# A change to a kernel

A Trainium2 kernel in raw Bass. Each change is traced through the code before it is run; then its result is given, and at the end why.

## The inputs

From the reference program:

~~~python
D_MODEL = 1024
BATCH = 1
SEQ = 512
DEPTH = 2
HEAD_DIM = 64
N_HEADS_A = D_MODEL // (2 * HEAD_DIM)
N_KV_GROUPS = 2
HEADS_PER_GROUP = N_HEADS_A // N_KV_GROUPS
A_WIDTH = N_HEADS_A * HEAD_DIM
KV_WIDTH = N_KV_GROUPS * HEAD_DIM
ROPE_DIM = HEAD_DIM // 4
ROPE_THETA = 500000.0
CMP_BLOCK = 32
CMP_STRIDE = 16
CMP_HIDDEN = 2 * HEAD_DIM
SEL_BLOCK = 64
SEL_TOPK = 16
WINDOW = 512
Q_CHUNK = 128
N_BRANCH = 3
CONV_WIDTH = 3
B_WIDTH = D_MODEL - A_WIDTH
P_IN = A_WIDTH + 6 * KV_WIDTH + N_BRANCH * N_HEADS_A + 3 * B_WIDTH
POOL_WINDOWS = (2, 4, 8, 16)
POOL_GROUP = D_MODEL // len(POOL_WINDOWS)
D_FF = 2816
N_EVEN = (DEPTH + 1) // 2
N_ODD = DEPTH // 2
EPS = 1e-6
NEG = -1e30
kernel_name = 'hybrid_nsa_shortconv_pool_macaron'
_drawn_inputs = setup_inputs
def setup_inputs(seed: int = 0) -> dict:
    key = jax.random.key(seed)
    ks = jax.random.split(key, 20)
    f32 = jnp.float32
    def nrm(k, shape, fan_in):
        return jax.random.normal(k, shape, f32) * (fan_in ** -0.5)
    def gain(k, shape):
        return 1.0 + 0.02 * jax.random.normal(k, shape, f32)
    x = jax.random.normal(ks[0], (BATCH, SEQ, D_MODEL), f32)
    positions = jnp.broadcast_to(jnp.arange(SEQ, dtype=jnp.int32), (BATCH, SEQ))
    return {
        'x': x,
        'positions': positions,
        'ffn_norm': gain(ks[1], (DEPTH, 2, D_MODEL)),
        'ffn_w_gate': nrm(ks[2], (DEPTH, 2, D_MODEL, D_FF), D_MODEL),
        'ffn_w_up': nrm(ks[3], (DEPTH, 2, D_MODEL, D_FF), D_MODEL),
        'ffn_w_down': nrm(ks[4], (DEPTH, 2, D_FF, D_MODEL), D_FF),
        'mix_norm': gain(ks[5], (DEPTH, D_MODEL)),
        'hyb_w_in': nrm(ks[6], (N_EVEN, D_MODEL, P_IN), D_MODEL),
        'hyb_q_norm': gain(ks[7], (N_EVEN, HEAD_DIM)),
        'hyb_k_norm': gain(ks[8], (N_EVEN, N_BRANCH, HEAD_DIM)),
        'hyb_cmp_pos': 0.02 * jax.random.normal(ks[9], (N_EVEN, 2, CMP_BLOCK, HEAD_DIM), f32),
        'hyb_cmp_w1': nrm(ks[10], (N_EVEN, 2, CMP_BLOCK * HEAD_DIM, CMP_HIDDEN), CMP_BLOCK * HEAD_DIM),
        'hyb_cmp_w2': nrm(ks[11], (N_EVEN, 2, CMP_HIDDEN, HEAD_DIM), CMP_HIDDEN),
        'hyb_conv_w': nrm(ks[12], (N_EVEN, CONV_WIDTH, B_WIDTH), CONV_WIDTH),
        'hyb_w_out': nrm(ks[13], (N_EVEN, A_WIDTH + B_WIDTH, D_MODEL), A_WIDTH + B_WIDTH),
        'pool_w': nrm(ks[14], (N_ODD, len(POOL_WINDOWS), POOL_GROUP, POOL_GROUP), POOL_GROUP),
        'pool_scale': 0.5 + 0.05 * jax.random.normal(ks[15], (N_ODD, D_MODEL), f32),
    }
def setup_inputs(seed=0):
    import zlib
    import numpy as np
    out = dict(_drawn_inputs(seed))
    spreads = {}
    factors = {'ffn_norm': 3.444,
     'hyb_q_norm': 8.0,
     'hyb_k_norm': 8.0,
     'hyb_cmp_pos': 8.0,
     'pool_scale': 8.0}
    for name, (base, spread) in spreads.items():
        noise = np.random.default_rng([zlib.crc32(name.encode()), seed]).standard_normal(out[name].shape)
        drawn = base * np.exp(spread * noise) if base else spread * noise
        out[name] = jnp.asarray(drawn.astype(out[name].dtype))
    for name, factor in factors.items():
        out[name] = (out[name] * factor).astype(out[name].dtype)
    return out
~~~

## The kernel

This version passes the check below. Parts that the changes do not touch are left out, as marked.

~~~python
from contextlib import ExitStack
import numpy as np
import concourse.bass as bass
from concourse import mybir
F32 = mybir.dt.float32
F32R = mybir.dt.float32r
BF16 = mybir.dt.bfloat16
I32 = mybir.dt.int32
ALU = mybir.AluOpType
ACT = mybir.ActivationFunctionType
AX_X = mybir.AxisListType.X
P = 128
T = 512
D = 1024
KD = D // P
F = 2816
KF = F // P
KH2 = KF // 2
DH = 64
HEADS = 8
NQ = 4
NC = 31
NCP = 32
EPS = 1e-6
NEG = -1e30
TE = T + 16
# ... lines 27 to 31 left out
U_FFN = {0: 0}
U_MIX = U_FFN[0] + 2 * KF + 2 * KD
U_W1 = U_MIX + 7
U_LOOP = U_W1 + 4
# ... lines 36 to 58 stand in the diff
def tile_order(version):
    return [*range(LATE, KD - 1), *range(LATE), KD - 1] if version == 2 else [*range(KD)]
STATS = ["x0", "x1", "ks", "kw", "q0", "q1", "q2", "kc", "q3", "x2", "x3", "x4", "x5"]
AUX = ["gains", "rows", "pos", "rot_ks", "rot_kw", "t_vs", "t_vw", "t_gates", "rot_q0", "rot_q1", "rot_q2", "w2", "rot_kc",
       "t_vc", "rot_q3"]
LAST_P = 24
OUT_AFTER = ((0, 1), (2, 3), (4, 5), (6, 7))
OUT_PARTS = ((0, 2), (2, 4), (4, 6), (6, 7), (7, 8))
R_FFN, R_MIX, R_PSC, R_CONV, R_QN, R_KN, R_POS, N_ROWS = 0, 32, 48, 56, 68, 69, 72, 104
C_ID, C_ONE, C_BLK, C_ROT, C_MASK = 0, 128, 256, 384, 512
# ... lines 69 to 78 stand in the diff
    c[:, C_BLK:C_BLK + P] = (r[:, None] // DH == r[None, :] // DH)
    for d in range(P):
# ... lines 81 to 86 left out
    c[:, C_MASK:C_MASK + P] = np.where(r[None, :] > r[:, None], NEG, 0.0)
    n = np.arange(NCP)
    for q in range(NQ):
# ... lines 90 to 99 stand in the diff
    for bits in (9, 20):
        part = np.floor(rest * 2.0 ** bits) / 2.0 ** bits
# ... lines 102 to 110 left out
def build(nc, A, out):
    with ExitStack() as ctx:
        def sb(name, shape, dt=F32, where=ctx):
            return where.enter_context(nc.sbuf_tensor(name, shape, dt))
        def sem(name):
            return ctx.enter_context(nc.semaphore(name))
        consts = sb("consts", [P, N_CONST])
        ident_b = sb("ident_b", [P, P], BF16)
        ones_r = sb("ones_r", [P, P], F32R)
        mask_b = sb("mask_b", [P, P + NQ * NCP], BF16)
        cols = sb("cols", [P, N_ROWS])
        x_t = sb("x_t", [P, KD * T])
        with ExitStack() as before_output:
            xg_hi = sb("xg_hi", [P, KD * T], F32R, before_output)
        out_rows = sb("out_rows", [P, NQ, D])
        xg_lo = sb("xg_lo", [P, KD * T], F32R)
        raw = sb("raw", [P, 4, KH2 * P])
        w_hi = sb("w_hi", [P, 2, KH2 * P], F32R)
        w_lo = sb("w_lo", [P, 2, KH2 * P], F32R)
# ... lines 130 to 133 left out
        work2, sq, ss, ms = (scratch[:, i, :] for i in range(4))
        rstd = sb("rstd", [P, T])
        cos_t = sb("cos_t", [P, TE])
        sin_t = sb("sin_t", [P, TE])
# ... lines 138 to 144 stand in the diff
            x_in = sb("x_in", [P, NQ, D], F32, once)
            rows = sb("rows", [N_ROWS, P], F32, once)
            pos_i = sb("pos_i", [1, T], I32, once)
            pos_f = sb("pos_f", [1, T], F32, once)
        with ExitStack() as ffn_ctx:
            act_hi = sb("act_hi", [P, KF * T], F32R, ffn_ctx)
            act_lo = sb("act_lo", [P, KF * T], F32R, ffn_ctx)
        with ExitStack() as mix_ctx:
# ... lines 153 to 177 left out
            gate = mb("gate", [P, 2, NQ * 24])
            small = mb("small", [P, 2, 10])
# ... lines 180 to 188 stand in the diff
        ps_aux = ctx.enter_context(nc.psum_tensor("ps_aux", [P, T], F32))
        raw_landed = [sem(f"raw_landed{i}") for i in range(4)]
# ... lines 191 to 200 left out
        lo_ready = sem("lo_ready")
        unit_done = sem("unit_done")
# ... lines 203 to 205 left out
        x_ready = sem("x_ready")
        xg_hi_ready = sem("xg_hi_ready")
        xg_lo_ready = sem("xg_lo_ready")
        sq_ready = sem("sq_ready")
        ss_step = sem("ss_step")
        ss_hi_ready = sem("ss_hi_ready")
        ss_lo_ready = sem("ss_lo_ready")
        stat_done = sem("stat_done")
        ms_ready = sem("ms_ready")
        root_ready = sem("root_ready")
# ... lines 216 to 220 left out
        act_lo_ready = sem("act_lo_ready")
# ... lines 222 to 226 left out
        pair_step = sem("pair_step")
# ... lines 228 to 234 stand in the diff
        turn_ready = sem("turn_ready")
# ... lines 236 to 279 left out
        pt_lo_ready = sem("pt_lo_ready")
# ... lines 281 to 289 stand in the diff
        ident = consts[:, C_ID:C_ID + P]
        ones = consts[:, C_ONE:C_ONE + P]
        block_ones = consts[:, C_BLK:C_BLK + P]
        rot = consts[:, C_ROT:C_ROT + P]
        freq = consts[:, C_FREQ:C_FREQ + 1]
        def tile_of(tensor, d):
            return tensor[:, bass.ds(d * T, T)]
# ... lines 297 to 299 left out
        def square_of(d):
            return scratch[:, 1 - d % 2, :]
        def head_tiles(name):
            return STATS.index(name) - STATS.index("ks") + 1
        def turned_parts(slot_):
            if slot_:
                return pt_b[:, 0, :], pt_b[:, 1, :]
            return xg_hi[:, 4 * T:8 * T], xg_lo[:, 4 * T:8 * T]
        def prob_of(s):
            if s % 4 < 2:
                return prob[:, s % 4, :]
# ... lines 311 to 332 stand in the diff
            def load_x(h):
                for q in range(NQ):
                    sp.dma_start(x_in[:, q, h * T:(h + 1) * T],
                                 A["x"][0, q * P:(q + 1) * P, h * T:(h + 1) * T]).then_inc(x_landed[NQ * h + q], 16)
            def load(n, i, *parts):
                at_least(sp, lo_ready, n - 3 + 4 * i)
                for dst, src in parts:
                    sp.dma_start(dst, src).then_inc(raw_landed[n % 4], 16)
            def slot(n, blocks=KD):
                return raw[:, n % 4, 0:blocks * P].rearrange("p (k f) -> p k f", f=P)
            def blocks_of(w):
                return w.rearrange("(k p) f -> p k f", p=P)
# ... lines 345 to 354 left out
            def load_vectors():
# ... lines 356 to 362 left out
                sp.dma_start(rows[R_POS:N_ROWS, :], A["hyb_cmp_pos"].rearrange("l c (j e) d -> (l c j) (e d)", e=2)).then_inc(rows_landed, 16)
                sp.dma_start(pos_i[:, :], A["positions"]).then_inc(pos_landed, 16)
                for g in range(2):
                    sp.dma_start(w2_raw[:, :, g, :], A["hyb_cmp_w2"][0].rearrange("c h d -> h c d")).then_inc(w2_landed, 16)
            def load_ffn(ffn):
# ... lines 368 to 373 left out
                else:
# ... lines 375 to 382 stand in the diff
                load(U_MIX + u, 0, (slot(U_MIX + u), blocks_of(w_in[:, col:col + P])))
            for u in range(4):
                w1 = A["hyb_cmp_w1"][0, u // 2][(u % 2) * KD * P:(u % 2 + 1) * KD * P, :]
# ... lines 386 to 395 left out
            for d in range(KD):
                n = U_OUT + d
                w = w_out[:, d * P:(d + 1) * P]
                load(n, 0, *((slot(n)[g * DH:(g + 1) * DH, 0:4, :],
# ... lines 400 to 409 stand in the diff
                sp.dma_start(out[0, :, first * P:end * P].rearrange("(q p) f -> p q f", p=P),
                             out_rows[:, :, first * P:end * P]).then_inc(out_stored, 16)
            sp.wait_ge(out_stored, 16 * len(OUT_PARTS))
        @block.tensor
        def _(pe):
            mm = nc.tensor.matmul
            def three(bank, hi, lo, x_hi, x_lo, first, last, **kw):
                mm(bank, hi, x_hi, start=first, stop=False, **kw)
                mm(bank, hi, x_lo, start=False, stop=False, **kw)
                return mm(bank, lo, x_hi, start=False, stop=last, **kw)
            def stat(index, weights, source, cols_=T):
# ... lines 421 to 427 stand in the diff
            def first_unit():
                for place, k in enumerate(FIRST_ORDER):
# ... lines 430 to 444 left out
            def unit(n, i, bank, x_hi, x_lo, k0=0, first=True, last=True, version=None, midway=None):
                pe.wait_ge(lo_ready, n + 1 + 4 * i)
                order = range(BLOCKS[n]) if version is None else tile_order(version)
                for place, k in enumerate(order):
                    if midway and place == midway[0]:
                        midway[1]()
                    if version is not None:
                        pe.wait_ge(xg_lo_ready, KD * XG_OF[version] + place + 1)
                    last_mm = three(bank, w_hi[:, n % 2, k * P:(k + 1) * P], w_lo[:, n % 2, k * P:(k + 1) * P],
                                    tile_of(x_hi, k0 + k), tile_of(x_lo, k0 + k),
                                    first and place == 0, last and place == BLOCKS[n] - 1)
                last_mm.then_inc(unit_done, 1)
            def up(ffn, version, i, peeled):
                for u in range(4):
# ... lines 459 to 461 left out
                    if peeled and version == 0:
                        if u == 0:
                            first_unit()
# ... lines 465 to 472 stand in the diff
                            turn_rows()
                        if u == 3:
                            pe.wait_ge(aux_free, AUX.index("pos"))
                            pe.wait_ge(pos_ready, 1)
                            mm(ps_aux[:, :], ones[0:1, :], pos_f[0:1, :], start=True, stop=True).then_inc(aux_done, 1)
            def spread_rstd():
                pe.wait_ge(const_landed, 16)
                pe.wait_ge(diag_ready, 1)
                for q in range(NQ):
                    last_mm = mm(ps_stat[:, q * P:(q + 1) * P], ones, work2[:, q * P:(q + 1) * P], start=True, stop=True)
                last_mm.then_inc(stat_done, 1)
# ... lines 484 to 487 left out
            def down(ffn, version_out, i, leaving=False):
                for u in range(4):
                    n, d, h = U_FFN[ffn] + 2 * KF + u, 2 * i + u // 2, u % 2
                    if h == 0:
                        pe.wait_ge(x_ready, KD * version_out + d - 1)
                    pe.wait_ge(act_lo_ready, KF * ffn + (h + 1) * KH2)
                    unit(n, i, ps_y[:, u // 2, :], act_hi, act_lo, k0=h * KH2, first=(h == 0), last=(h == 1))
                    if leaving:
                        for o in OUT_AFTER[u]:
                            leave(o)
            def leave(d):
                pe.wait_ge(x_ready, KD * 6 + d + 1)
# ... lines 500 to 504 left out
            def run_ffn(ffn, version, version_out):
# ... lines 506 to 512 stand in the diff
            pe.wait_ge(ident_landed, 16)
            pe.wait_ge(gains_landed, 16)
            nc.tensor.transpose(ps_aux[:, 0:R_MIX], rows[0:R_MIX, :], ident[0:R_MIX, 0:R_MIX]).then_inc(aux_done, 1)
            def turn_x(q, tiles):
                pe.wait_ge(x_landed[NQ * (tiles[0] // 4) + q], 16)
                for d in tiles:
                    if d == 5 and q == 0:
                        pe.wait_ge(aux_free, 1)
                    if d >= 6 and q == 0:
                        pe.wait_ge(x_ready, COPY_ORDER.index(d - 6) + 1)
# ... lines 523 to 708 left out
            def from_attention(d):
                n = U_OUT + d
                for k in range(4):
                    last_mm = three(ps_s[:, 2 + d % 2, :], w_hi[:, n % 2, k * P:(k + 1) * P],
                                    w_lo[:, n % 2, k * P:(k + 1) * P],
                                    tile_of(xg_hi, k), tile_of(xg_lo, k), False, k == 3)
                last_mm.then_inc(unit_done, 1)
# ... lines 716 to 721 left out
            for d in range(2, KD):
                from_conv(d)
# ... lines 724 to 747 stand in the diff
            def copy(dst, src):
                return nc.scalar.copy(dst, src)
            def split(n, i=0):
                at_least(act, unit_done, n - 1 + 4 * i)
                act.wait_ge(raw_landed[n % 4], landed_by(n) + 16 * DMAS[n] * i)
                copy(w_hi[:, n % 2, 0:BLOCKS[n] * P], raw[:, n % 4, 0:BLOCKS[n] * P]).then_inc(hi_ready, 1)
            def xg_high(d, gain):
                nc.scalar.activation(tile_of(xg_hi, d), tile_of(x_t, d), ACT.Copy,
                                     scale=cols[:, bass.ds(gain + d, 1)]).then_inc(xg_hi_ready, 1)
            def take_x(version, d, gain, odd=None):
                at_least(act, ss_step, KD * version + d - 1)
                act.wait_ge(x_ready, KD * version + d + 1)
                if gain is not None:
                    xg_high(d, gain)
                nc.scalar.activation(square_of(d % 2 if odd is None else odd), tile_of(x_t, d),
                                     ACT.Square).then_inc(sq_ready, 1)
            def sums_high(version):
                act.wait_ge(ss_step, KD * (version + 1))
                copy(ss_parts[:, 0, :], ss[:, :]).then_inc(ss_hi_ready, 1)
            def root(name, width, cols_=T, i=0):
                index = STATS.index(name) + i
                act.wait_ge(stat_done, index + 1)
                at_least(act, root_ready, index)
                nc.scalar.activation(ms[:, 0:cols_], ps_stat[:, 0:cols_], ACT.Sqrt, scale=1.0 / width,
                                     bias=eps_col[:, :]).then_inc(ms_ready, 1)
# ... lines 773 to 786 left out
            def down(ffn, version_out, gain, b, i, last=False):
                for u in range(4):
                    d = 2 * (b + i) + u // 2
                    n = U_FFN[ffn] + 2 * KF + 4 * b + u + 2
                    if n < U_END:
                        split(n, i)
                    if u % 2 and version_out < 6:
                        take_x(version_out, d, gain, u // 2)
            def square_tokens(h, q):
                act.wait_ge(x_landed[NQ * h + q], 16)
                at = NQ * h + q
                nc.scalar.activation(squared_tokens[at], x_in[:, q, h * T:(h + 1) * T], ACT.Square,
                                     accum_out=sums_t[:, at:at + 1]).then_inc(token_sq, 1)
            def first_high(d):
                if d == 0:
                    act.wait_ge(x_ready, 1)
                else:
                    act.wait_ge(x_turned, d + 1)
                nc.scalar.activation(tile_of(xg_hi, d), turned_banks[d] if d else tile_of(x_t, 0), ACT.Copy,
                                     scale=cols[:, R_FFN + d:R_FFN + d + 1]).then_inc(xg_hi_ready, 1)
            def first_root():
                for q in range(1, NQ):
                    square_tokens(1, q)
# ... lines 810 to 818 stand in the diff
                    first_root()
                nc.scalar.preload_act_table(ACT.Silu)
                up(ffn, 0, 0, first=True)
                with act.Fori(1, KF // 2 - 1) as i:
                    up(ffn, 0, i)
                up(ffn, KF // 2 - 1, 0)
                if ffn == 0:
# ... lines 826 to 832 stand in the diff
                copy(ident_b[:, :], ident).then_inc(consts_cast, 1)
                copy(mask_b[:, :], consts[:, C_MASK:C_CMASK + NQ * NCP]).then_inc(consts_cast, 1)
                act.wait_ge(turn_ready, 1)
                nc.scalar.activation(turns, ang, ACT.Abs).then_inc(trig_ready, 1)
                nc.scalar.activation(sin_t[:, 0:T], ang, ACT.Sin).then_inc(trig_ready, 1)
                act.wait_ge(trig_ready, 2)
                nc.scalar.activation(cos_t[:, 0:T], turns, ACT.Sin, scale=-1.0,
                                     bias=half[:, :]).then_inc(trig_ready, 1)
            act.dma_start(consts[:, 0:P], A["consts"][:, 0:P]).then_inc(ident_landed, 16)
            act.dma_start(rows[R_FFN:R_MIX, :], A["ffn_norm"].rearrange("l h (k p) -> (l h k) p", p=P)).then_inc(gains_landed, 16)
# ... lines 843 to 1023 left out
            act.wait_ge(unit_done, U_OUT + KD)
            for d in range(LATE):
                xg_high(d, R_FFN + 8)
# ... lines 1027 to 1068 stand in the diff
            tt = nc.vector.tensor_tensor
            stt = nc.vector.scalar_tensor_tensor
            ts = nc.vector.tensor_scalar
            steps = [0]
            def then(ins):
                steps[0] += 1
                ins.then_inc(dve_step, 1)
                dve.wait_ge(dve_step, steps[0])
            def split(n, i=0):
                dve.wait_ge(hi_ready, n + 1 + 4 * i)
                size = BLOCKS[n] * P
# ... lines 1080 to 1086 stand in the diff
                    at_least(dve, gained, head_tiles(name) - 1 + i)
                dve.wait_ge(ms_ready, STATS.index(name) + i + 1)
                nc.vector.reciprocal(dst, ms[:, 0:cols_]).then_inc(root_ready, 1)
            def xg_low(version, d, gain):
                place = tile_order(2).index(d) if version == 2 else d
                dve.wait_ge(xg_hi_ready, KD * XG_OF[version] + place + 1)
                stt(tile_of(xg_lo, d), tile_of(x_t, d), cols[:, bass.ds(gain + d, 1)], f32(tile_of(xg_hi, d)),
                    ALU.mult, ALU.subtract).then_inc(xg_lo_ready, 1)
# ... lines 1095 to 1123 left out
            def down(ffn, version_out, gain, b, i):
                for u in range(4):
                    n, d = U_FFN[ffn] + 2 * KF + 4 * b + u, 2 * (b + i) + u // 2
                    if n + 2 < U_END:
                        split(n + 2, i)
                    if u % 2:
                        dve.wait_ge(unit_done, n + 1 + 4 * i)
                        stt(tile_of(x_t, d), ps_y[:, u // 2, :], 0.5, tile_of(x_t, d), ALU.mult,
                            ALU.add).then_inc(x_ready, 1)
                        if gain is not None:
                            xg_low(version_out, d, gain)
                    if version_out == 6 and b:
                        for o in OUT_AFTER[u]:
                            leave(o)
# ... lines 1138 to 1144 left out
            def first_rstd():
# ... lines 1146 to 1148 left out
                tt(root_t, sums_t[:, 0:NQ], sums_t[:, NQ:2 * NQ], ALU.add).then_inc(ss_step, KD)
                dve.wait_ge(pos_landed, 16)
                nc.vector.tensor_copy(pos_f[:, :], pos_i[:, :]).then_inc(pos_ready, 1)
                dve.wait_ge(ms_ready, 1)
                nc.vector.reciprocal(rstd_t, root_t).then_inc(token_rstd, 1)
                dve.wait_ge(token_rstd, 1)
                for q in range(NQ):
                    last = ts(work2[:, q * P:(q + 1) * P], ident, rstd_t[:, q:q + 1], None, ALU.mult)
                last.then_inc(diag_ready, 1)
            def positions():
# ... lines 1159 to 1167 stand in the diff
                    first_rstd()
                up(ffn, version, 0, 0, first=True)
                if version == 0:
                    dve.wait_ge(const_landed, 16)
                    dve.wait_ge(aux_done, AUX.index("pos") + 1)
                    ts(ang, ps_aux[:, :], freq, None, ALU.mult).then_inc(aux_free, 1)
                with dve.Fori(1, KF // 2 - 1) as i:
                    up(ffn, version, 0, i)
# ... lines 1176 to 1183 stand in the diff
            copy_x(0)
            first_low(1)
# ... lines 1186 to 1193 left out
            def scaled(n, p, dst, src_rows=slice(0, P), i=0):
                dve.wait_ge(unit_done, n + 1 + 4 * i)
                bank = ps_y[:, 0, :] if p == LAST_P else ps_s[:, p % 4, :]
# ... lines 1197 to 1450 left out
            for d in range(KD):
                split(U_OUT + d + 2)
                dve.wait_ge(unit_done, U_OUT + d + 1)
                tt(tile_of(x_t, d), ps_s[:, 2 + d % 2, :], tile_of(x_t, d), ALU.add).then_inc(x_ready, 1)
                if LATE <= d < KD - 1:
                    xg_low(2, d, R_FFN + 8)
            for d in (*range(LATE), KD - 1):
# ... lines 1458 to 1506 stand in the diff
            tt = nc.gpsimd.tensor_tensor
            ts = nc.gpsimd.tensor_scalar
            steps = [0]
            def then(ins):
                steps[0] += 1
                ins.then_inc(pool_step, 1)
                pool.wait_ge(pool_step, steps[0])
            def sums(version, tiles=KD):
                for d in range(tiles):
                    pool.wait_ge(sq_ready, KD * (version - 1) + d + 1)
                    if d == 0:
                        at_least(pool, stat_done, STATS.index(f"x{version}"))
# ... lines 1519 to 1525 stand in the diff
                tt(m1[:, :], work[:, slot_, :], cos_t[:, 0:T], ALU.mult).then_inc(m1_ready, 1)
            nc.gpsimd.memset(sin_t[:, T:TE], 0.0)
            then(nc.gpsimd.memset(cos_t[:, T:TE], 0.0))
# ... lines 1529 to 1535 left out
            ts(ang, ang, 3.1415925, -3.1415925, ALU.min, ALU.max).then_inc(turn_ready, 1)
# ... lines 1537 to 1569 left out
            pool.wait_ge(unit_done, U_OUT)
            for slot_ in range(2):
                for part in turned_parts(slot_):
                    zeros = part.rearrange("p (b k h q) -> p b k h q", b=2, k=4, h=2)[:, :, 2 * slot_ + 1, 0, :]
                    last = tt(zeros, consts[:, 0:2 * P].rearrange("p (b q) -> p b q", b=2),
                              consts[:, 0:2 * P].rearrange("p (b q) -> p b q", b=2), ALU.subtract)
            last.then_inc(probs_zeroed, 1)
            with pool.Fori(0, 8) as head:
# ... lines 1578 to 1597 stand in the diff
    import concourse.bacc as bacc
# ... lines 1599 to 1608 left out
~~~

## The check

Each version is built for the chip and then run in the instruction-level simulator with its race detector on. The run must end, and the outputs must be finite and agree with the reference within bounds. A version can fail by a data race, a semaphore race, a deadlock, NaN or inf, wrong values, a read of memory that it has not written, or a refusal by the build. The simulator fills memory that was never written with NaN and refuses most reads of bytes that still belong to an earlier tile. The race detector takes semaphore waits and drains, with what follows from them, as order. Queue order serves between TensorE's matmuls and transposes, except in the row-tile case below; on another engine it does not order a compute instruction's write after an earlier compute instruction's read, whatever the distance. It also counts as data races, when nothing orders them, two engines on one PSUM bank and 32-partition quadrant, reads included; two matmuls from different row tiles of one tiling mode into one bank and quadrant; and two Pool instructions in which different Q7 cores both read or both write the same 16 partitions, the cores being counted from each operand's start partition. A wait on an engine's compute instruction covers its earlier compute instructions. Most reads of SBUF or PSUM bytes last written under another tensor's name are refused, padding included.

## Change 1, to the kernel above

~~~diff
--- before.py
+++ after.py
@@ -36,23 +36,28 @@
 U_OUT = U_LOOP + 16
 U_FFN[1] = U_OUT + KD
 U_FFN[2] = U_FFN[1] + 2 * KF + 2 * KD
-U_POOL = U_FFN[2] + 2 * KF + 2 * KD
-U_FFN[3] = U_POOL + 4
+U_TAIL = U_FFN[2] + 2 * KF + 2 * KD - 4
+U_GROUP = (U_TAIL + 2, U_TAIL + 4, U_TAIL + 6, U_TAIL + 7)
+U_FFN[3] = U_TAIL + 8
 U_END = U_FFN[3] + 2 * KF + 2 * KD
 BLOCKS = [KD] * U_END
 DMAS = [1] * U_END
 for ffn in range(4):
     for u in range(2 * KD):
         BLOCKS[U_FFN[ffn] + 2 * KF + u] = KH2
+for n in range(U_TAIL, U_FFN[3]):
+    BLOCKS[n] = 4 if n in U_GROUP else KH2
 for u in range(4):
-    BLOCKS[U_POOL + u] = 4
     DMAS[U_LOOP + 4 * u] = 2
 for u in range(KD):
     DMAS[U_OUT + u] = 3
 def landed_by(n):
     return 16 * sum(DMAS[m] for m in range(n % 4, n + 1, 4))
 XG_OF = {version: version for version in range(6)}
-POOL_ORDER = (0, 3, 1, 2)
+WINDOWS = (2, 4, 8, 16)
+BAND_AT = (0, 129, 260, 395)
+N_BAND = 538
+SUMS_OF = {1: 1, 2: 2, 3: 3, 5: 4}
 LATE = NQ
 COPY_ORDER = (0, 1, 4, 3, 2, 5, 6, 7)
 FIRST_ORDER = (1, 0, 2, 3, 4, 5, 6, 7)
@@ -69,10 +74,10 @@
 C_CMASK = 640
 C_FREQ = 768
 C_VALID = 769
-C_POOL = 770
-N_CONST = C_POOL + 64
+N_CONST = 770
+C_BAND = P
 def shape_constants():
-    c = np.zeros((P, N_CONST), np.float32)
+    c = np.zeros((P, N_CONST + 2 * N_BAND), np.float32)
     r = np.arange(P)
     c[:, C_ID:C_ID + P] = np.eye(P)
     c[:, C_ONE:C_ONE + P] = 1.0
@@ -90,10 +95,12 @@
         bad = (16 * n[None, :] + 31 > q * P + r[:, None]) | (n[None, :] >= NC)
         c[:, C_CMASK + q * NCP:C_CMASK + (q + 1) * NCP] = np.where(bad, NEG, 0.0)
     c[:, C_VALID] = r >= 31
-    c[:, C_POOL] = 0.0
-    c[:, C_POOL + 1:C_POOL + 16] = 1.0
-    for g, w in ((1, 4), (2, 8), (3, 16)):
-        c[:, C_POOL + 16 * g:C_POOL + 16 * g + 16] = w / np.minimum(np.arange(16) + 1, w)
+    for g, w in enumerate(WINDOWS):
+        later = np.arange(P - 1 + w)[None, :] - r[:, None]
+        inside = (later >= 0) & (later < w)
+        counts = np.minimum(np.arange(P - 1 + w) + 1, w)[None, :]
+        for at, many in ((0, w), (N_BAND, counts)):
+            c[:, N_CONST + at + BAND_AT[g]:N_CONST + at + BAND_AT[g] + P - 1 + w] = inside / many - (later == 0)
     return c
 def circle_parts():
     out, rest = [], 2 * np.pi
@@ -138,7 +145,7 @@
         w2_raw = sb("w2_raw", [P, 2, 2, DH])
         half = sb("half", [P, 1])
         token = sb("token", [P, 80])
-        sums_t, root_t, rstd_t = token[:, 0:8], token[:, 8:12], token[:, 12:16]
+        sums_t, root_t, rstd_t, one_col = token[:, 0:8], token[:, 8:12], token[:, 12:16], token[:, 16:17]
         ang, turns, step_ = sin_t[:, 0:T], cos_t[:, 0:T], ss[:, :]
         eps_col = sb("eps_col", [P, 1])
         with ExitStack() as once:
@@ -180,9 +187,8 @@
             small_c = mb("small_c", [P, 5, NQ])
             w2_hi, w2_lo = (q_parts[:, i, 0:2 * P].rearrange("p (c d) -> p c d", c=2) for i in range(2))
         with ExitStack() as pool_ctx:
-            h_pad = sb("h_pad", [P, KD, TE], F32, pool_ctx)
-            sums_v = [sb(f"sums_v{i}", [P, 2, TE], F32, pool_ctx) for i in range(2)]
-            sums_p = [sb(f"sums_p{i}", [P, 2, TE], F32, pool_ctx) for i in range(2)]
+            z_t = sb("z_t", [P, NQ, D], F32, pool_ctx)
+            sq_tiles = sb("sq_tiles", [P, KD, T], F32, pool_ctx)
         ps_s = ctx.enter_context(nc.psum_tensor("ps_s", [P, 4, T], F32))
         ps_y = ctx.enter_context(nc.psum_tensor("ps_y", [P, 2, T], F32))
         ps_stat = ctx.enter_context(nc.psum_tensor("ps_stat", [P, T], F32))
@@ -228,7 +234,6 @@
         odd_ready = sem("odd_ready")
         max_step = sem("max_step")
         sum_step = sem("sum_step")
-        pool_zeroed = sem("pool_zeroed")
         kc_hi_ready = sem("kc_hi_ready")
         conv_step = sem("conv_step")
         kc_ready = sem("kc_ready")
@@ -281,9 +286,12 @@
         pv_done = sem("pv_done")
         o_hi_ready = sem("o_hi_ready")
         o_lo_ready = sem("o_lo_ready")
-        y_copied = sem("y_copied")
-        z_ready = sem("z_ready")
-        less_z = sem("less_z")
+        band_landed = sem("band_landed")
+        band_zeroed = sem("band_zeroed")
+        z_done = sem("z_done")
+        z_by_act = sem("z_by_act")
+        z_by_dve = sem("z_by_dve")
+        band_done = sem("band_done")
         out_turned = sem("out_turned")
         out_copied = sem("out_copied")
         out_stored = sem("out_stored")
@@ -311,22 +319,17 @@
             return scratch[:, 2 * (s % 4) - 4:2 * (s % 4) - 2, :].rearrange("p b k -> p (b k)")
         def f32(ap):
             return ap.bitcast(F32)
-        def normed(tt, g):
-            z = h_pad[:, 2 * g:2 * g + 2, 16:TE]
-            return tt(z, z, rstd[:, :].unsqueeze(1).to_broadcast([P, 2, T]), ALU.mult)
-        def window_sum(tt, then, g, buffers):
-            src = h_pad[:, 2 * g:2 * g + 2, :]
-            for level in range(g + 1):
-                dst, back = buffers[level % 2], 1 << level
-                then(tt(dst[:, :, 16:TE], src[:, :, 16 - back:TE - back], src[:, :, 16:TE],
-                        ALU.add if g else ALU.subtract))
-                src = dst
-            then(tt(src[:, :, 16:32], src[:, :, 16:32],
-                    consts[:, C_POOL + 16 * g:C_POOL + 16 * g + 16].unsqueeze(1).to_broadcast([P, 2, 16]), ALU.mult))
-            return src
-        def x_less_z(tt, g):
-            x = x_t[:, 2 * g * T:(2 * g + 2) * T].rearrange("p (k t) -> p k t", k=2)
-            return tt(x, x, h_pad[:, 2 * g:2 * g + 2, 16:TE], ALU.subtract)
+        late_banks = [ps_stat[:, :], ps_y[:, 0, :], ps_y[:, 1, :], ps_aux[:, :]]
+        z_banks = [[ps_s[:, b, :] for b in range(NQ)], late_banks]
+        band_banks = [ps_s[:, 1, :], ps_s[:, 2, :], ps_s[:, 3, :], ps_aux[:, :], ps_stat[:, :], ps_y[:, 0, :], ps_y[:, 1, :],
+                      ps_s[:, 1, :]]
+        def band(g, b):
+            width = min(T, b * P + P - 1 + WINDOWS[g]) - b * P
+            if b:
+                return consts[:, C_BAND + BAND_AT[g]:C_BAND + BAND_AT[g] + width]
+            if g < 3:
+                return cos_t[:, BAND_AT[g]:BAND_AT[g] + width]
+            return sin_t[:, 0:width]
         block = ctx.enter_context(nc.Block())
         @block.sync
         def _(sp):
@@ -375,8 +378,25 @@
                     load_up(ffn, 0)
                 with sp.Fori(1, KF // 2) as i:
                     load_up(ffn, i)
-                with sp.Fori(0, KD // 2) as i:
+                with sp.Fori(0, KD // 2 - (ffn == 2)) as i:
                     load_down(ffn, i)
+            def load_bands():
+                sp.wait_ge(unit_done, U_OUT + KD)
+                sp.wait_ge(x_ready, 3 * KD)
+                early = N_CONST + N_BAND
+                sp.dma_start(consts[:, C_BAND:C_BAND + N_BAND], A["consts"][:, N_CONST:early]).then_inc(band_landed, 16)
+                sp.dma_start(cos_t[:, 0:BAND_AT[3]], A["consts"][:, early:early + BAND_AT[3]]).then_inc(band_landed, 16)
+                sp.dma_start(sin_t[:, 0:N_BAND - BAND_AT[3]],
+                             A["consts"][:, early + BAND_AT[3]:early + N_BAND]).then_inc(band_landed, 16)
+            def load_tail():
+                w = A["ffn_w_down"][1, 0]
+                for n in range(U_TAIL, U_FFN[3]):
+                    if n in U_GROUP:
+                        load(n, 0, (raw[:, n % 4, 0:4 * P].rearrange("p (k f) -> p k f", k=2),
+                                    blocks_of(A["pool_w"][0, U_GROUP.index(n)])))
+                    else:
+                        d, h = (KD - 2, n - U_TAIL) if n < U_TAIL + 2 else (KD - 1, (n - U_TAIL - 3) // 2)
+                        load(n, 0, (slot(n, KH2), blocks_of(w[h * KH2 * P:(h + 1) * KH2 * P, d * P:(d + 1) * P])))
             load_ffn(0)
             w_in = A["hyb_w_in"][0]
             for u, col in enumerate((COL_KS, COL_KW, COL_KC, COL_VC, COL_VS, COL_VW, COL_G)):
@@ -400,10 +420,9 @@
                               w[g * 4 * DH:(g + 1) * 4 * DH, :].rearrange("(j p) f -> p j f", p=DH)) for g in range(2)),
                      (slot(n)[:, 4:8, :], blocks_of(w[T:2 * T, :])))
             load_ffn(1)
+            load_bands()
             load_ffn(2)
-            for u, g in enumerate(POOL_ORDER):
-                n = U_POOL + u
-                load(n, 0, (raw[:, n % 4, 0:4 * P].rearrange("p (k f) -> p k f", k=2), blocks_of(A["pool_w"][0, g])))
+            load_tail()
             load_ffn(3)
             for first, end in OUT_PARTS:
                 sp.wait_ge(out_copied, end)
@@ -421,7 +440,7 @@
                 at_least(pe, ms_ready, index)
                 mm(ps_stat[:, 0:cols_], weights, source, start=True, stop=True).then_inc(stat_done, 1)
             def total_stat(version):
-                pe.wait_ge(ss_lo_ready, version)
+                pe.wait_ge(ss_lo_ready, SUMS_OF[version])
                 at_least(pe, ms_ready, STATS.index(f"x{version}"))
                 mm(ps_stat[:, :], ones_r[:, :], ss_parts[:, 0, :], start=True, stop=False)
                 mm(ps_stat[:, :], ones_r[:, :], ss_parts[:, 1, :], start=False, stop=True).then_inc(stat_done, 1)
@@ -465,8 +484,9 @@
                             continue
                         if u >= 2:
                             pe.wait_ge(x_ready, COPY_ORDER.index(4 if u == 2 else 3) + 1)
+                    stat_unit, stat_place = (2, 2) if version == 5 else (1, 4)
                     unit(n, i, ps_s[:, (u % 2) * 2 + u // 2, :], xg_hi, xg_lo, version=version if fresh else None,
-                         midway=(4, lambda: total_stat(version)) if peeled and u == 1 and version else None)
+                         midway=(stat_place, lambda: total_stat(version)) if peeled and u == stat_unit and version else None)
                     if peeled and version == 0:
                         if u == 2:
                             spread_rstd()
@@ -506,7 +526,7 @@
                 up(ffn, version, 0, True)
                 with pe.Fori(1, KF // 2) as i:
                     up(ffn, version, i, False)
-                with pe.Fori(0, KD // 2 - (ffn == 3)) as i:
+                with pe.Fori(0, KD // 2 - (ffn >= 2)) as i:
                     down(ffn, version_out, i)
                 if ffn == 3:
                     down(ffn, version_out, KD // 2 - 1, leaving=True)
@@ -724,24 +744,80 @@
                 from_attention(d)
             run_ffn(1, 2, 3)
             run_ffn(2, 3, 4)
-            banks = [ps_s[:, 0, :], ps_s[:, 1, :], ps_s[:, 2, :], ps_s[:, 3, :], ps_y[:, 0, :], ps_y[:, 1, :],
-                     ps_aux[:, :], ps_stat[:, :]]
-            for u, g in enumerate(POOL_ORDER):
-                n = U_POOL + u
-                pe.wait_ge(lo_ready, n + 1)
+            def last_down(n, d, h):
+                if h == 0:
+                    pe.wait_ge(x_ready, KD * 4 + d - 1)
+                pe.wait_ge(act_lo_ready, KF * 2 + (h + 1) * KH2)
+                unit(n, 0, ps_y[:, d % 2, :], act_hi, act_lo, k0=h * KH2, first=h == 0, last=h == 1)
+            def mix(g, b, k):
+                n, bank = U_GROUP[g], z_banks[g // 2][b][:, g % 2 * 2 * P:(g % 2 + 1) * 2 * P]
+                token_hi, token_lo = (x[:, (2 * g + k) * T + b * P:(2 * g + k) * T + (b + 1) * P] for x in (xg_hi, xg_lo))
+                w_h, w_l = (w[:, n % 2, k * 2 * P:(k + 1) * 2 * P] for w in (w_hi, w_lo))
+                mm(bank, token_hi, w_h, start=k == 0, stop=False)
+                mm(bank, token_hi, w_l, start=False, stop=False)
+                return mm(bank, token_lo, w_h, start=False, stop=k == 1)
+            def mix_group(g):
+                pe.wait_ge(lo_ready, U_GROUP[g] + 1)
                 pe.wait_ge(xg_lo_ready, KD * XG_OF[4] + 2 * g + 2)
-                if u == 2:
-                    pe.wait_ge(x_ready, KD * 5)
-                if u == 3:
-                    pe.wait_ge(ms_ready, STATS.index("x4") + 1)
-                for o in range(2):
+                for b in range(NQ):
                     for k in range(2):
-                        at = (2 * k + o) * P
-                        last_mm = three(banks[2 * u + o], w_hi[:, n % 2, at:at + P], w_lo[:, n % 2, at:at + P],
-                                        tile_of(xg_hi, 2 * g + k), tile_of(xg_lo, 2 * g + k), k == 0, k == 1)
+                        last_mm = mix(g, b, k)
                 last_mm.then_inc(unit_done, 1)
-                if u == 1:
-                    total_stat(4)
+            def token_sums():
+                pe.wait_ge(ss_step, KD * 5)
+                pe.wait_ge(sq_ready, KD * 4)
+                for b in range(NQ):
+                    mm(ps_aux[:, b:b + 1], ss[:, b * P:(b + 1) * P], one_col, start=True, stop=False)
+                    last_mm = mm(ps_aux[:, b:b + 1], square_of(KD - 1)[:, b * P:(b + 1) * P], one_col, start=False, stop=True)
+                last_mm.then_inc(stat_done, 1)
+            def band_product(d):
+                g, bank = d // 2, band_banks[d]
+                if d == 0:
+                    pe.wait_ge(z_by_act, 2)
+                    pe.wait_ge(z_by_dve, 2)
+                if d == 3:
+                    pe.wait_ge(z_by_act, 4)
+                    pe.wait_ge(z_by_dve, 4)
+                if d == KD - 1:
+                    pe.wait_ge(x_ready, KD * 5 + 1)
+                mm(bank, mask_b[:, 0:P], mask_b[:, 0:P].unsqueeze(1).to_broadcast([P, NQ, P]), start=True, stop=False)
+                for b in range(NQ):
+                    cols_ = band(g, b)
+                    last_mm = mm(bank[:, b * P:b * P + cols_.shape[1]], z_t[:, b, d * P:(d + 1) * P], cols_, start=False,
+                                 stop=b == NQ - 1)
+                last_mm.then_inc(band_done, 1)
+            last_down(U_TAIL, KD - 2, 0)
+            last_down(U_TAIL + 1, KD - 2, 1)
+            mix_group(0)
+            last_down(U_TAIL + 3, KD - 1, 0)
+            mix_group(1)
+            last_down(U_TAIL + 5, KD - 1, 1)
+            pe.wait_ge(lo_ready, U_GROUP[2] + 1)
+            pe.wait_ge(xg_lo_ready, KD * XG_OF[4] + 6)
+            pe.wait_ge(x_ready, KD * 4 + KD - 1)
+            for b in range(NQ - 1):
+                if b == 2:
+                    pe.wait_ge(x_ready, KD * 4 + KD)
+                for k in range(2):
+                    mix(2, b, k)
+            token_sums()
+            pe.wait_ge(lo_ready, U_GROUP[3] + 1)
+            pe.wait_ge(xg_lo_ready, KD * XG_OF[4] + 7)
+            for b in range(NQ - 1):
+                mix(3, b, 0)
+            pe.wait_ge(ms_ready, STATS.index("x4") + 1)
+            mix(2, NQ - 1, 0)
+            mix(2, NQ - 1, 1).then_inc(unit_done, 1)
+            mix(3, NQ - 1, 0)
+            pe.wait_ge(xg_lo_ready, KD * XG_OF[4] + 8)
+            for b in range(NQ):
+                last_mm = mix(3, b, 1)
+                last_mm.then_inc(z_done, 1)
+            pe.wait_ge(z_done, NQ)
+            pe.wait_ge(band_landed, 16 * 3)
+            pe.wait_ge(band_zeroed, 1)
+            for d in range(KD):
+                band_product(d)
             run_ffn(3, 5, 6)
         @block.scalar
         def _(act):
@@ -810,9 +886,12 @@
                 act.wait_ge(ss_step, KD)
                 nc.scalar.activation(root_t, root_t, ACT.Sqrt, scale=1.0 / D, bias=eps_col[:, :]).then_inc(ms_ready, 1)
             def run_ffn(ffn, version, version_out, gain):
+                if version == 5:
+                    split(U_FFN[ffn] + 2)
                 if version:
                     sums_high(version)
-                split(U_FFN[ffn] + 2)
+                if version != 5:
+                    split(U_FFN[ffn] + 2)
                 if version:
                     root(f"x{version}", D)
                 else:
@@ -826,7 +905,8 @@
                     rope_tables()
                 with act.Fori(0, KD // 2 - 1) as i:
                     down(ffn, version_out, gain, 0, i)
-                down(ffn, version_out, gain, KD // 2 - 1, 0)
+                if ffn != 2:
+                    down(ffn, version_out, gain, KD // 2 - 1, 0)
             def rope_tables():
                 act.wait_ge(const_landed, 16)
                 copy(ones_r[:, :], ones)
@@ -1027,42 +1107,37 @@
             take_x(2, KD - 1, R_FFN + 8)
             run_ffn(1, 2, 3, R_FFN + 16)
             run_ffn(2, 3, 4, R_MIX + KD)
-            banks = [ps_s[:, 0, :], ps_s[:, 1, :], ps_s[:, 2, :], ps_s[:, 3, :], ps_y[:, 0, :], ps_y[:, 1, :],
-                     ps_aux[:, :], ps_stat[:, :]]
-            def take_product(u):
-                act.wait_ge(unit_done, U_POOL + u + 1)
-                for o in range(2):
-                    d = 2 * POOL_ORDER[u] + o
-                    last = nc.scalar.activation(h_pad[:, d, 16:TE], banks[2 * u + o], ACT.Copy,
-                                                scale=cols[:, R_PSC + d:R_PSC + d + 1])
-                last.then_inc(y_copied, 1)
-            def gained_x(g):
-                for d in (2 * g, 2 * g + 1):
-                    act.wait_ge(x_ready, KD * 5 + d + 1)
-                    xg_high(d, R_FFN + 24)
-            def square_x(d):
-                act.wait_ge(ss_step, KD * 5 + d - 1)
-                nc.scalar.activation(square_of(d), tile_of(x_t, d), ACT.Square).then_inc(sq_ready, 1)
+            def scale_tokens(half, b):
+                nc.scalar.activation(z_t[:, b, half * T:(half + 1) * T], z_banks[half][b], ACT.Copy,
+                                     scale=rstd_t[:, b:b + 1]).then_inc(z_by_act, 1)
+            def pooled(d):
+                act.wait_ge(x_ready, KD * 5 + d + 1)
+                xg_high(d, R_FFN + 24)
+                nc.scalar.activation(sq_tiles[:, d, :], tile_of(x_t, d), ACT.Square).then_inc(sq_ready, 1)
+            split(U_TAIL + 2)
+            split(U_TAIL + 3)
+            take_x(4, KD - 2, R_MIX + KD)
+            split(U_TAIL + 4)
+            split(U_TAIL + 5)
             nc.scalar.preload_act_table(ACT.Sqrt)
-            split(U_POOL + 2)
-            sums_high(4)
-            take_product(0)
-            root("x4", D)
-            take_product(1)
-            split(U_POOL + 3)
-            take_product(2)
-            split(U_POOL + 4)
-            take_product(3)
-            split(U_POOL + 5)
-            gained_x(0)
-            gained_x(1)
-            square_x(0)
-            square_x(1)
-            gained_x(2)
-            square_x(2)
-            gained_x(3)
-            for d in range(3, KD):
-                square_x(d)
+            split(U_TAIL + 6)
+            split(U_TAIL + 7)
+            act.wait_ge(ss_step, KD * 4 + KD - 2)
+            act.wait_ge(x_ready, KD * 4 + KD)
+            nc.scalar.activation(square_of(KD - 1), tile_of(x_t, KD - 1), ACT.Square).then_inc(sq_ready, 1)
+            xg_high(KD - 1, R_MIX + KD)
+            act.wait_ge(stat_done, STATS.index("x4") + 1)
+            nc.scalar.activation(root_t, ps_aux[:, 0:NQ], ACT.Sqrt, scale=1.0 / D, bias=eps_col[:, :]).then_inc(ms_ready, 1)
+            act.wait_ge(root_ready, STATS.index("x4") + 1)
+            for b in (0, 2):
+                scale_tokens(0, b)
+            split(U_TAIL + 8)
+            for b in (0, 2):
+                act.wait_ge(z_done, b + 1)
+                scale_tokens(1, b)
+            split(U_TAIL + 9)
+            for d in range(KD):
+                pooled(d)
             run_ffn(3, 5, 6, None)
         @block.vector
         def _(dve):
@@ -1080,7 +1155,7 @@
                 tt(w_lo[:, n % 2, 0:size], raw[:, n % 4, 0:size], f32(w_hi[:, n % 2, 0:size]),
                    ALU.subtract).then_inc(lo_ready, 1)
             def sums_low(version):
-                dve.wait_ge(ss_hi_ready, version)
+                dve.wait_ge(ss_hi_ready, SUMS_OF[version])
                 tt(ss_parts[:, 1, :], ss[:, :], f32(ss_parts[:, 0, :]), ALU.subtract).then_inc(ss_lo_ready, 1)
             def invert(name, dst, cols_=T, i=0):
                 if name[0] != "x":
@@ -1159,9 +1234,12 @@
                 dve.wait_ge(aux_done, AUX.index("rows") + 1)
                 nc.vector.tensor_copy(cols[:, R_MIX:N_ROWS], ps_aux[:, R_MIX:N_ROWS]).then_inc(aux_free, 1)
             def run_ffn(ffn, version, version_out, gain):
+                if version == 5:
+                    split(U_FFN[ffn] + 2)
                 if version:
                     sums_low(version)
-                split(U_FFN[ffn] + 2)
+                if version != 5:
+                    split(U_FFN[ffn] + 2)
                 if version:
                     invert(f"x{version}", rstd[:, :])
                 else:
@@ -1176,8 +1254,10 @@
                 up(ffn, version, KF // 2 - 1, 0)
                 with dve.Fori(0, KD // 2 - 1) as i:
                     down(ffn, version_out, gain, 0, i)
-                down(ffn, version_out, gain, KD // 2 - 1, 0)
+                if ffn != 2:
+                    down(ffn, version_out, gain, KD // 2 - 1, 0)
             nc.vector.memset(eps_col[:, :], EPS)
+            nc.vector.memset(one_col, 1.0)
             then(nc.vector.memset(half[:, :], float(np.pi / 2)))
             dve.wait_ge(aux_done, 1)
             nc.vector.tensor_copy(cols[:, 0:R_MIX], ps_aux[:, 0:R_MIX]).then_inc(aux_free, 1)
@@ -1458,49 +1538,40 @@
                 xg_low(2, d, R_FFN + 8)
             run_ffn(1, 2, 3, R_FFN + 16)
             run_ffn(2, 3, 4, R_MIX + KD)
-            def pool_group(g, meanwhile=None):
-                dve.wait_ge(y_copied, POOL_ORDER.index(g) + 1)
-                z = normed(tt, g)
-                if g == 2:
-                    z.then_inc(z_ready, 1)
-                    dve.wait_ge(z_ready, 1)
-                else:
-                    then(z)
-                if meanwhile is not None:
-                    split(meanwhile)
-                total = window_sum(tt, then, g, sums_v)
-                if g == 2:
-                    dve.wait_ge(less_z, 2)
-                elif g == 1:
-                    then(x_less_z(tt, g))
-                add_mean(g, total)
-            def add_mean(g, total):
-                for o in range(2):
-                    x = tile_of(x_t, 2 * g + o)
-                    stt(x, total[:, o, 16:TE], 1.0 / (2 << g), x, ALU.mult, ALU.add).then_inc(x_ready, 1)
-            def lows(g):
-                for d in (2 * g, 2 * g + 1):
-                    xg_low(5, d, R_FFN + 24)
-            split(U_POOL + 2)
-            sums_low(4)
-            invert("x4", rstd[:, :])
+            def add_down(n, d):
+                dve.wait_ge(unit_done, n + 1)
+                stt(tile_of(x_t, d), ps_y[:, d % 2, :], 0.5, tile_of(x_t, d), ALU.mult, ALU.add).then_inc(x_ready, 1)
+            def scale_tokens(half, b):
+                ts(z_t[:, b, half * T:(half + 1) * T], z_banks[half][b], rstd_t[:, b:b + 1], None,
+                   ALU.mult).then_inc(z_by_dve, 1)
+            def add_pooled(d):
+                dve.wait_ge(band_done, d + 1)
+                stt(tile_of(x_t, d), band_banks[d], cols[:, R_PSC + d:R_PSC + d + 1], tile_of(x_t, d), ALU.mult,
+                    ALU.add).then_inc(x_ready, 1)
+            split(U_TAIL + 2)
+            add_down(U_TAIL + 1, KD - 2)
+            split(U_TAIL + 3)
+            xg_low(4, KD - 2, R_MIX + KD)
+            split(U_TAIL + 4)
+            split(U_TAIL + 5)
+            split(U_TAIL + 6)
+            add_down(U_TAIL + 5, KD - 1)
+            split(U_TAIL + 7)
+            xg_low(4, KD - 1, R_MIX + KD)
+            dve.wait_ge(ms_ready, STATS.index("x4") + 1)
+            nc.vector.reciprocal(rstd_t, root_t).then_inc(root_ready, 1)
             dve.wait_ge(root_ready, STATS.index("x4") + 1)
-            dve.wait_ge(pool_zeroed, 1)
-            pool_group(0, meanwhile=U_POOL + 3)
-            split(U_POOL + 4)
-            pool_group(1)
-            lows(0)
-            split(U_POOL + 5)
-            pool_group(2)
-            lows(1)
-            dve.wait_ge(less_z, 1)
-            add_mean(3, sums_p[1])
-            lows(2)
-            lows(3)
-            for d in range(KD // 2, KD):
-                dve.wait_ge(sq_ready, KD * 4 + d + 1)
-                dve.wait_ge(ss_step, KD * 5 + d)
-                tt(ss[:, :], ss[:, :], square_of(d), ALU.add).then_inc(ss_step, 1)
+            for b in (1, 3):
+                scale_tokens(0, b)
+            for b in (1, 3):
+                dve.wait_ge(z_done, b + 1)
+                scale_tokens(1, b)
+            split(U_TAIL + 8)
+            for d in range(KD):
+                add_pooled(d)
+                xg_low(5, d, R_FFN + 24)
+                if d == 3:
+                    split(U_TAIL + 9)
             run_ffn(3, 5, 6, None)
         @block.gpsimd
         def _(pool):
@@ -1519,7 +1590,7 @@
                         nc.gpsimd.tensor_copy(ss[:, :], square_of(d)).then_inc(ss_step, 1)
                     else:
                         pool.wait_ge(ss_step, KD * version + d)
-                        tt(ss[:, :], ss[:, :], square_of(d), ALU.add).then_inc(ss_step, 1)
+                        tt(ss[:, :], ss[:, :], square_of(d), ALU.add).then_inc(ss_step, KD - d if d == tiles - 1 else 1)
             def cosine(name, slot_, i=0):
                 pool.wait_ge(gained, head_tiles(name) + i)
                 at_least(pool, rope_ready, head_tiles(name) - 1 + i)
@@ -1578,20 +1649,17 @@
                 pool.wait_ge(c_scale_ready, head + 1)
                 tt(prob_c[:, :, :], prob_c[:, :, :], small_c[:, 3, :].unsqueeze(2).to_broadcast([P, NQ, NCP]),
                    ALU.mult).then_inc(c_p_scaled, 1)
-            for version in (2, 3, 4):
-                sums(version)
-            for pad in (h_pad, *sums_v, *sums_p):
-                last = nc.gpsimd.memset(pad[:, :, 0:16], 0.0)
-            last.then_inc(pool_zeroed, 1)
-            pool.wait_ge(pool_zeroed, 1)
-            pool.wait_ge(root_ready, STATS.index("x4") + 1)
-            pool.wait_ge(y_copied, POOL_ORDER.index(3) + 1)
-            then(normed(tt, 3))
-            window_sum(tt, then, 3, sums_p)
-            x_less_z(tt, 3).then_inc(less_z, 1)
-            pool.wait_ge(z_ready, 1)
-            x_less_z(tt, 2).then_inc(less_z, 1)
-            sums(5, KD // 2)
+            sums(2)
+            nc.gpsimd.memset(mask_b[:, :], 0.0).then_inc(band_zeroed, 1)
+            sums(3)
+            sums(4, KD - 1)
+            pool.wait_ge(xg_lo_ready, KD * XG_OF[5] + 4)
+            pool.wait_ge(sq_ready, KD * 4 + 2)
+            tt(ss[:, :], sq_tiles[:, 0, :], sq_tiles[:, 1, :], ALU.add).then_inc(ss_step, 2)
+            for d in range(2, KD):
+                pool.wait_ge(sq_ready, KD * 4 + d + 1)
+                pool.wait_ge(ss_step, KD * 5 + d)
+                tt(ss[:, :], ss[:, :], sq_tiles[:, d, :], ALU.add).then_inc(ss_step, 1)
 _INS = ["x", "positions", "ffn_norm", "ffn_w_gate", "ffn_w_up", "ffn_w_down", "mix_norm", "hyb_w_in", "hyb_q_norm",
         "hyb_k_norm", "hyb_cmp_pos", "hyb_cmp_w1", "hyb_cmp_w2", "hyb_conv_w", "hyb_w_out", "pool_w", "pool_scale"]
 def kernel(**inputs):
~~~

### Trace

1. The diff, in order.
   - Unit numbers: `U_TAIL = U_FFN[2] + 2 * KF + 2 * KD - 4`, `U_GROUP`, `U_FFN[3] = U_TAIL + 8`, and `BLOCKS` for the tail.
   - Constants: the pool corrections go, and band tables are added in DRAM columns past `N_CONST`.
   - SBUF: `one_col`, `z_t` and `sq_tiles` come in; `h_pad`, `sums_v` and `sums_p` go out.
   - Semaphores: `band_landed`, `band_zeroed`, `z_done`, `z_by_act`, `z_by_dve` and `band_done` are new.
   - SP: `load_bands`, `load_tail`, and one down trip fewer for ffn 2.
   - PE: `SUMS_OF`, a later total for version 5, and the new tail of downs, mixes, token sums and band products.
   - ACT and DVE: new tails, and a new order at the head of `run_ffn` for version 5.
   - Pool: `sums(4, KD - 1)`, the zeroing of `mask_b`, and the version 5 sums.

2. Unit numbering. Write T for `U_TAIL`, which is U_FFN[2]+44+12 = U_FFN[2]+56. T and T+1 are the two halves of d=6, T+2 is group 0, T+3 is d=7 h=0, T+4 is group 1, T+5 is d=7 h=1, and T+6 and T+7 are groups 2 and 3. `load_tail` computes h as (3-3)//2=0 and (5-3)//2=1, which agrees. U_FFN[3] is U_FFN[2]+64, as it was before, so the raw slots modulo 4 do not shift. In the down loops, `split(n + 2, i)` ends at 44+3+2+8 = 57, which is T+1. The tail splits start at T+2, so no unit is skipped.

3. Bands. Do the widths fit? They are 129, 131, 135 and 143, so the offsets are 0, 129, 260 and 395 and the total is 538. `consts[:, 128:666]` leaves `C_FREQ` at 768 and `C_VALID` at 769 intact. `cos_t` takes 395 columns and `sin_t` takes 143, both of 528. `load_bands` waits for `unit_done` U_OUT+KD and `x_ready` 24, which is the end of the mixer. The later tables use `w` and the early block uses `counts`, and `band(g, 0)` reads the early one. The declared width of `A["consts"]` and its first full load are left out.

4. Sums for version 4. `sums(4, 7)` takes `ss_step` from 32 to 38 over d=0..5, and d=6 adds KD-6=2, giving 40. ACT's square of d=7 waits for 32+6=38, so d=5's use of the same scratch slice is finished. PE waits for `ss_step` 40 and `sq_ready` 32, and the eighth version 4 square brings `sq_ready` to 32. These counts close.

5. PSUM flags in the mixes. Each start clears the written bits over its whole bank and quadrants, as the Trainium skill's PSUM page states. In banks b=0..2, group 2 has run both k before `mix(3, b, 0)` starts. In `ps_aux`, the token sums finish a column before the next start, and `ms_ready` for x4 precedes `mix(2, 3, 0)`. No open group loses its bits.

6. Bank readers. `ps_y` 0 and 1 are rewritten after `x_ready` 39 and 40, that is, after DVE's `add_down`. `ps_s` is read by `scale_tokens(0, b)` after `stat_done`, and PE's first band product waits for `z_by_act` 2 and `z_by_dve` 2. At d=3 it waits for 4 and 4 before using `ps_aux`. At d=7 it waits for `x_ready` 41 before reusing `ps_s[:, 1]`. `z_t` and `sq_tiles` may share bytes with `act_hi`, whose last PE reads precede `stat_done` for x4. Nothing is open here.

7. `unit_done` in the tail, counted by hand. The convention is that unit n takes the count to n+1; DVE's `add_down(U_TAIL + 1, ...)` waits for `n + 1`, which confirms it. The increments are:
   - `last_down(U_TAIL)`: T+1.
   - `last_down(U_TAIL + 1)`: T+2.
   - `mix_group(0)`: T+3.
   - `last_down(U_TAIL + 3)`: T+4.
   - `mix_group(1)`: T+5.
   - `last_down(U_TAIL + 5)`: T+6.
   - `mix(2, NQ - 1, 1).then_inc(unit_done, 1)`: T+7.

   Group 3 is unit T+7. Its end is `last_mm = mix(3, b, 1)` and `last_mm.then_inc(z_done, 1)`, four times. `mix` itself holds no increment, and `mix_group(3)` is never called. `band_product` increments only `band_done`. Does anything else raise the count to T+8 before ffn 3? None of the printed PE lines between there and `run_ffn(3, 5, 6)` does. The count stays at T+7.

8. Who needs T+8? ACT's `split(n)` has `at_least(act, unit_done, n - 1 + 4 * i)`. `split(U_TAIL + 8)` needs T+7 and passes. `split(U_TAIL + 9)` needs T+8. It stands before `for d in range(KD): pooled(d)`, so ACT stops there and `xg_high(0, R_FFN + 24)` never runs.

9. Could PE supply T+8 by finishing ffn 3's first unit, T+8? That unit has `version=5` and waits for `xg_lo_ready` KD*5+0+1 = 41. DVE's `xg_low(5, 0)` waits for `xg_hi_ready` 41, and only `pooled(0)` on ACT gives that. `pooled(0)` is behind ACT's stopped split. DVE does `add_pooled(0)`, giving `x_ready` 41, so PE completes all eight band products, then stops on `xg_lo_ready`. The cycle is ACT on PE's unit T+8, PE on DVE's `xg_low`, and DVE on ACT's `xg_high`. Pool waits for `xg_lo_ready` 44, and SP is held behind the stopped splits and output copies. No timing breaks the cycle.

10. Remaining places. The zero matmul reads `mask_b` after `band_zeroed`, and the memset follows `sums(2)`, whose last square follows ACT's wait for U_OUT+KD. Its moving operand has three dimensions against a two-dimensional bank, both of 512 elements; the Trainium skill does not say how a builder judges that. `SUMS_OF` maps 5 to 4 because version 4 no longer calls `sums_high`, so the fourth `ss_hi_ready` belongs to version 5. That agrees.

11. Weighing. The missing `unit_done` increment for unit T+7 is met on every schedule and blocks ACT, PE and DVE together. The order checks up to that point closed, and the builder question of step 10 is only a small possibility. The forecast is a hang at `split(U_TAIL + 9)`.

Verdict before the run: it deadlocks (chance of passing: 4 in 100).

### Result

The version deadlocked.

~~~text
DeadlockException: Deadlock detected!
simulate(): machine quiescent with 52 timeline(s) still parked — deadlock:
  core 0 I-3789: parked on SemWait { wait: SyncWait { sync_type: semaphore, id: 128, ant_name: Some("xg_lo_ready"), wait_mode: sem_ge_imm, wait_value: Some(41), wait_reg: None }, receive_overhead_ns: 29 }
  core 0 I-3811: parked on Dev
~~~

## Trying a fix

Steps 7 to 9 already found this fault: PE's first `version=5` unit is parked on `xg_lo_ready` 41 because unit `U_TAIL + 7` never raises `unit_done`. The repair supplies that one increment on the first zero matmul, which follows PE's wait for `z_done` `NQ`.

~~~diff
--- before.py
+++ after.py
@@ -781,5 +781,7 @@
                 if d == KD - 1:
                     pe.wait_ge(x_ready, KD * 5 + 1)
-                mm(bank, mask_b[:, 0:P], mask_b[:, 0:P].unsqueeze(1).to_broadcast([P, NQ, P]), start=True, stop=False)
+                cleared = mm(bank, mask_b[:, 0:P], mask_b[:, 0:P].unsqueeze(1).to_broadcast([P, NQ, P]), start=True, stop=False)
+                if d == 0:
+                    cleared.then_inc(unit_done, 1)
                 for b in range(NQ):
                     cols_ = band(g, b)
~~~

`unit_done` reaches `U_TAIL + 8` once, after group 3 has read its weights, so `split(U_TAIL + 9)` passes and ACT can run `pooled(0)`. The first band product needs only two scalings from each of ACT and DVE, and these precede that split, so no new cycle arises. Later unit counts match n + 1 again. A race or wrong values in the final feed-forward part could still have been hidden, but its counts and bank reuse close on paper. Chance of passing: 88 in 100.

The patched version passed the check.

The run confirms that the missing increment was the fault; the patched version was not run on a chip. It cures the deadlock but orders more than the fault requires: unit `U_TAIL + 7` is reported only after `band_landed`, `band_zeroed` and the first scalings. The forecast's "needs only two scalings from each of ACT and DVE" is false: the first band product also needs `z_done` 4, `band_landed` 48 and `band_zeroed` 1, none behind `split(U_TAIL + 9)`. The forecast's closing of the final feed-forward part also rested on lines of `up` that are left out here; for those the passing run is the evidence.

## Why change 1 failed

The rule that decides the case stands in the code: a wait needs an increment that can arrive, and `split(n)` takes its count from the unit number, so `unit_done` has to rise by one for each unit. Before the change, the loop over `POOL_ORDER` ended each of its four units with `last_mm.then_inc(unit_done, 1)`. A chip would hang as well (not run), since its engines synchronise only through semaphores, by the Trainium skill's architecture page.

The trace in hindsight. The verdict was right. Step 7 decided it by counting the `unit_done` increments of the tail, and steps 8 and 9, which also hold, found the wait and closed the cycle. The deadlock arose in simulation, after the build, and the patched version keeps the zero matmul with its moving operand, so the builder doubt of step 10 is settled for build and simulator. Step 3 left open the width of `A["consts"]`, whose lines are left out; the patched version keeps the band loads unchanged and passed, so that doubt is settled too.

To carry over. When a unit of a semaphore-numbered pipeline is rewritten so that its last matmul signals a new semaphore, recount the old semaphore unit by unit and compare it with each later wait computed from the unit number.
